# A change to a kernel

A Trainium2 kernel in raw Bass. Each change is traced through the code before it is run; then its result is given, and at the end why.

## The inputs

From the reference program:

~~~python
D_MODEL = 1024
BATCH = 1
SEQ = 1024
DEPTH = 1
HEAD_DIM = 64
ATTN_WIDTH = 3 * D_MODEL // 4
N_ATTN_HEADS = ATTN_WIDTH // HEAD_DIM
CONV_WIDTH = D_MODEL - ATTN_WIDTH
MIX_WIDTH = ATTN_WIDTH + CONV_WIDTH
IN_WIDTH = 4 * ATTN_WIDTH + 4 * CONV_WIDTH
CONV_K = 3
DILATED_PATTERNS = ((128, 1), (512, 4), (2048, 16))
BLOCK = 128
ROPE_THETA = 10000.0
NORM_EPS = 1e-6
N_MEM = 256
EPS = 1e-6
MLSTM_HEADS = 4
MLSTM_HEAD_DIM = D_MODEL // MLSTM_HEADS
MLSTM_DIM = MLSTM_HEADS * MLSTM_HEAD_DIM
MLSTM_CHUNK = 128
CONV_WIDTH_2 = 4
SGU_GROUPS = 8
SGU_GROUP_DIM = D_MODEL // SGU_GROUPS
SGU_DIM = SGU_GROUPS * SGU_GROUP_DIM
SGU_CHUNK = 128
N_BRANCH = 2
IN_WIDTHS = (2 * MLSTM_DIM, MLSTM_DIM, MLSTM_DIM, MLSTM_HEADS, MLSTM_HEADS, SGU_DIM, SGU_DIM, N_BRANCH * D_MODEL)
IN_DIM = sum(IN_WIDTHS)
SPLIT_POINTS = tuple(int(s) for s in np.cumsum(IN_WIDTHS)[:-1])
XATTN_HEADS = 4
XATTN_HEAD_DIM = D_MODEL // XATTN_HEADS
XATTN_DIM = XATTN_HEADS * XATTN_HEAD_DIM
def setup_inputs(seed=0):
    out = dict(first_inputs(seed))
    for name, value in second_inputs(seed + 1).items():
        if name != "x":
            out[name + "_2"] = value
    return out
def setup_inputs(seed=0):
    import zlib
    import numpy as np
    out = dict(_drawn_inputs(seed))
    spreads = {}
    factors = {'norm_post_g': 4.059,
     'norm_mix_g_2': 3.753,
     'b_gate_2': 8.0,
     'conv_b_2': 49.031,
     'mh_norm_g_2': 6.629,
     'sgu_norm_g_2': 8.0,
     'b_s_2': 5.117,
     'norm_x_g_2': 8.0,
     'norm_mem_g_2': 8.0,
     'norm_moe_g_2': 3.042,
     'b_rg_2': 34.19,
     'b_re_2': 19.67,
     'norm_f_g_2': 7.917}
    for name, (base, spread) in spreads.items():
        noise = np.random.default_rng([zlib.crc32(name.encode()), seed]).standard_normal(out[name].shape)
        drawn = base * np.exp(spread * noise) if base else spread * noise
        out[name] = __import__('jax').numpy.asarray(drawn.astype(out[name].dtype))
    for name, factor in factors.items():
        out[name] = (out[name] * factor).astype(out[name].dtype)
    return out
~~~

## The kernel

This version passes the check below. Parts that the changes do not touch are left out, as marked.

~~~python
from contextlib import ExitStack
import numpy as np
import concourse.bass as bass
from concourse import mybir
F32 = mybir.dt.float32
F32R = mybir.dt.float32r
I32 = mybir.dt.int32
U32 = mybir.dt.uint32
ALU = mybir.AluOpType
ACT = mybir.ActivationFunctionType
AX = mybir.AxisListType.X
P = 128
D = 1024
S = 1024
KC = D // P
NT = S // P
BANK = 512
EPS = 1e-6
NEG = -1e30
HD = 64
AW = 768
NH = AW // HD
CW = 256
SCALE = HD ** -0.5
MH, MD, MV = 4, 256, 257
NMEM = 256
NE, NG, EPG, FF = 32, 4, 8, 512
# ... lines 28 to 59 left out
        self.sem, self.n = ctx.enter_context(nc.semaphore(name)), 0
    def inc(self, ins, by=1):
# ... lines 62 to 64 left out
class Core:
# ... lines 66 to 72 left out
    def sem(self, name):
        self.in_use.append(self.nc.alloc_semaphore(name=name))
        return self.in_use[-1]
# ... lines 76 to 79 left out
    def const(self, name):
        return self.small[:, CONST_AT[name]:CONST_AT[name] + CONST_COLS[name]]
# ... lines 82 to 102 left out
class Weights:
# ... lines 104 to 121 left out
        end = min(i1 + 1, len(self.sources))
# ... lines 123 to 127 left out
    def load(self, sp, q0=0, q1=None):
        for q in range(q0, 2 * len(self.sources) if q1 is None else q1):
# ... lines 130 to 132 left out
            at, k0 = 0, KC // 2 * (q % 2)
# ... lines 134 to 138 left out
    def round_hi(self, engine, emit, n):
        w = self.sources[n // KC][1]
        q = n // (KC // 2)
        engine.wait_ge(self.raw_in[q % 2], self.landed[q])
        if n >= self.R:
            i, k = divmod(n - self.R, KC)
            if k == KC - 1:
                engine.wait_ge(self.done, self.last[i] + 1)
            else:
                engine.wait_ge(self.chunk_used, (KC - 1) * i + k + 1)
        emit(self.hi[:, n % self.R, 0:w], self.half(q, w)[:, n % (KC // 2), :]).then_inc(self.hi_done, 1)
    def take_lo(self, engine, emit, n):
        w = self.sources[n // KC][1]
        engine.wait_ge(self.hi_done, n + 1)
# ... lines 153 to 161 left out
    def before(self, act, g):
# ... lines 163 to 176 left out
def norm_transposed(c, tag, src, gain, hT, n_tiles=NT, keep=None, gain_row=None, plain=None, next_weights=None,
# ... lines 178 to 181 left out
    with ExitStack() as s:
# ... lines 183 to 186 left out
        ss = s.enter_context(nc.sbuf_tensor(f"{tag}_ss", [P, n_tiles], F32))
        rms = s.enter_context(nc.sbuf_tensor(f"{tag}_rms", [P, n_tiles], F32))
        rstd = s.enter_context(nc.sbuf_tensor(f"{tag}_rstd", [P, n_tiles], F32))
        eps = s.enter_context(nc.sbuf_tensor(f"{tag}_eps", [P, 1], F32))
# ... lines 191 to 193 left out
        turned, taken = c.sem(f"{tag}_turned"), c.sem(f"{tag}_taken")
# ... lines 195 to 205 left out
        with nc.Block() as block:
            @block.sync
            def _(sp):
                for t in range(n_tiles):
                    if t >= SLOTS:
                        sp.wait_ge(turned, t - SLOTS + 1)
# ... lines 212 to 232 left out
            def _(act):
                def round_hi(t):
                    act.wait_ge(taken, t + 1)
                    nc.scalar.activation(hT.hi[:, :, t * P:(t + 1) * P], full[:, t % 2, :, :], ACT.Copy
# ... lines 237 to 239 left out
                for t in range(n_tiles):
                    act.wait_ge(x_in[t % SLOTS], 16 * (t // SLOTS + 1))
                    c.astep(act, nc.scalar.activation(sq[:, :], x[:, t % SLOTS, :], ACT.Square, accum_out=ss[:, t:t + 1]))
                    nc.scalar.activation(rms[:, t:t + 1], ss[:, t:t + 1], ACT.Sqrt, scale=1.0 / D,
                                         bias=eps[:, :]).then_inc(rms_ready, 1)
                    if plain is None and t >= 2:
                        round_hi(t - 2)
                if plain is None:
# ... lines 248 to 250 left out
            def _(dve):
                nc.vector.memset(eps[:, :], EPS).then_inc(eps_ready, 1)
                def evacuate(t):
                    dve.wait_ge(turned, t + 1)
                    if plain is None and t >= 2:
                        dve.wait_ge(rest, t - 1)
                    out = plain[:, :, t * P:(t + 1) * P] if plain is not None else full[:, t % 2, :, :]
                    nc.vector.tensor_tensor(out, ps[:, t % 2, :].rearrange("p (k n) -> p k n", k=KC),
                                            g[:, :].unsqueeze(2).to_broadcast([P, KC, P]), ALU.mult).then_inc(taken, 1)
                def take_rest(t):
                    sl = slice(t * P, (t + 1) * P)
# ... lines 262 to 264 left out
                for t in range(n_tiles):
                    dve.wait_ge(rms_ready, t + 1)
                    c.vstep(dve, nc.vector.reciprocal(rstd[:, t:t + 1], rms[:, t:t + 1]))
                    if t >= 2:
                        dve.wait_ge(turned, t - 1)
                    nc.vector.tensor_scalar(diag[:, t % 2, :], c.const("ident"), rstd[:, t:t + 1], None, ALU.mult
                                            ).then_inc(diag_ready, 1)
                    if t == 0:
                        dve.wait_ge(g_in, 16 if keep is None else 32)
                    if keep is not None:
# ... lines 275 to 278 left out
                    if plain is None and t >= 3:
# ... lines 280 to 282 left out
                if plain is None and n_tiles >= 3:
                    take_rest(n_tiles - 3)
                evacuate(n_tiles - 1)
                if plain is None:
# ... lines 287 to 289 left out
            def _(pe):
# ... lines 291 to 298 left out
                for t in range(n_tiles):
# ... lines 300 to 305 left out
                    ins.then_inc(turned, 1)
# ... lines 307 to 323 left out
def matmul_groups(pe, weights, hT, ps, n_banks, span=None):
    for g in span or range(len(weights.groups)):
        i, kind, a, w, t = weights.groups[g]
# ... lines 327 to 329 left out
        for k in range(KC):
# ... lines 331 to 334 left out
            if kind == "rows":
                tok, col = slice(t * P, (t + 1) * P), slice(a, a + w)
# ... lines 337 to 339 left out
            else:
                tok, col = slice(t * w, (t + 1) * w), slice(a, a + P)
# ... lines 342 to 347 left out
        yield g
def first_weights(c, stack):
    w = c.io["w_in"]
    qk_cols, v_at, g_at, c_at = 2 * AW, 2 * AW, 3 * AW, 4 * AW
    sources, groups, at = [], [], {}
# ... lines 353 to 355 left out
    at["v"] = len(groups)
# ... lines 357 to 359 left out
    at["gate"] = len(groups)
    for a, wd in ((0, BANK), (BANK, AW - BANK)):
        for sub in range(wd // P):
            for half in range(2):
                at[len(groups)] = (a // P + sub, half)
                groups.append((len(sources), "cols", sub * P, BANK, half))
        sources.append(([by_rows(w, g_at + a, g_at + a + wd)], wd))
    at["conv"] = len(groups)
    for j in range(CW // P):
        for half in range(2):
            for kind in range(4):
                groups.append((len(sources), "cols", kind * P, BANK, half))
        sources.append(([by_rows(w, c_at + kind * CW + j * P, c_at + kind * CW + (j + 1) * P)
                         for kind in range(4)], BANK))
    weights = Weights(c, stack, "p1", sources, groups, R=11)
    weights.at = at
    return weights
def project_first(c, weights, hT, q_dram, k_dram, v_dram, mixT):
    nc, io = c.nc, c.io
    groups, at = weights.groups, weights.at
    n_qk, n_v, n_g = at["v"], at["gate"], at["conv"]
    v_rows = v_dram.rearrange("(t p) d -> t p d", p=P)
    NB = 4
    with ExitStack() as s:
# ... lines 384 to 403 left out
        NHB = BANK // HD
        def rows_of_v(m, wd):
            quarters = v_sb[:, m % 2, 0:2 * wd].rearrange("p (a q n) -> p a q n", q=4, n=HD)
            return quarters[:, :, 0:4:3, :], quarters[:, :, 1:3, :]
        with nc.Block() as block:
# ... lines 409 to 422 left out
            def _(pe):
                def turn(g):
# ... lines 425 to 427 left out
                    for j in range(BANK // P):
                        ins = pe.transpose(pt[:, g % 2, j * P:(j + 1) * P], rot[:, g % 2, j * P:(j + 1) * P],
                                           c.const("ident"))
# ... lines 431 to 435 left out
            def _(dve):
# ... lines 437 to 443 left out
                for g in range(n_qk):
# ... lines 445 to 448 left out
                    cb = cos[:, t, :].unsqueeze(1).to_broadcast([P, NHB, 32])
                    sb = sin[:, t, :].unsqueeze(1).to_broadcast([P, NHB, 32])
# ... lines 451 to 465 left out
                for g in range(n_qk, n_v):
# ... lines 467 to 469 left out
                    nc.vector.tensor_tensor(lo, ps[:, g % NB, 0:wd].rearrange("p (a e n) -> p a e n", e=2, n=HD),
                                            hi.bitcast(F32), ALU.subtract).then_inc(freed, 1)
                for j in range(CW // P):
# ... lines 473 to 481 left out
                    nc.vector.tensor_tensor(mixT[:, AW // P + j, :], cz[:, 0, :], cz[:, 3, :],
                                            ALU.mult).then_inc(conv_done, 1)
            @block.scalar
            def _(act):
                def keep(g):
# ... lines 487 to 490 left out
                    nc.scalar.activation(qk_hi[:, g % 2, :, :], pt[:, g % 2, :].rearrange("p (j n) -> p j n", j=4),
                                         ACT.Copy).then_inc(rot_hi, 1)
# ... lines 493 to 505 left out
                weights.before(act, 0)
                for g in range(n_qk):
                    weights.before(act, g + 1)
# ... lines 509 to 512 left out
                for g in range(n_qk, len(groups)):
                    i, kind, a, wd, t = groups[g]
                    if g > n_qk:
                        weights.before(act, g)
                    act.wait_ge(done, g + 1)
                    if g < n_v:
# ... lines 519 to 521 left out
                        nc.scalar.activation(rows_of_v(m, wd)[0],
                                             ps[:, g % NB, 0:wd].rearrange("p (a e n) -> p a e n", e=2, n=HD),
                                             ACT.Copy).then_inc(v_hi, 1)
                    elif g < n_g:
                        chunk, half = at[g]
                        ins = nc.scalar.activation(mixT[:, chunk, half * BANK:(half + 1) * BANK], ps[:, g % NB, :],
                                                   ACT.Silu)
                    else:
# ... lines 530 to 533 left out
                        ins = nc.scalar.activation(cz[:, which, half * BANK:(half + 1) * BANK], ps[:, g % NB, :],
                                                   ACT.Silu if which == 3 else ACT.Copy)
# ... lines 536 to 545 left out
def attention(c, q_dram, k_dram, v_dram, mixT, next_weights):
    nc, io = c.nc, c.io
    HALF = NT // 2
    ROWS, BLOCKS, GROUPS = NH * NT, NH * 12, NH * 2
    FIRST_ROWS, FIRST_BLOCKS = 4, 4
    def row(i):
        return divmod(i, NT)
    def group_of(n):
        h, r = divmod(n, 12)
        return (2 * h, r) if r < FIRST_BLOCKS else (2 * h + 1, r - FIRST_BLOCKS)
    def ends(n):
        if n < 0 or n >= BLOCKS:
# ... lines 558 to 560 left out
    def rows_before(g):
        return NT * (g // 2) + HALF * (g % 2) + HALF
    def first_column(g, j):
        return max(0, j - HALF * (g % 2)) * P
    def items():
        for i in range(HALF):
            yield "row", i
        for h in range(NH):
            for j in range(HALF):
                yield "row", NT * h + HALF + j
                yield "block", 12 * h + j
            for j in range(NT):
                if h + 1 < NH and j in (0, 2, 4):
# ... lines 574 to 588 stand in the diff
        tot = s.enter_context(nc.sbuf_tensor("att_tot", [P, 2, 2, BANK], F32))
# ... lines 590 to 607 stand in the diff
        with nc.Block() as block:
            @block.sync
            def _(sp):
                sp.dma_start(logc[:, :], c.const_dram("logc")).then_inc(logc_in, 16)
                for h in range(NH):
                    b, hp, at = h % 2, h // 2, slice(HD * (h % 2), HD * (h % 2) + HD)
                    if h >= 2:
                        sp.wait_ge(scored, NT * (h - 1))
                    for half in range(2):
                        to = slice(HD * half, HD * half + HD)
                        sp.dma_start(qs[to, b, :].bitcast(F32), q_dram[half, hp, at, :]).then_inc(qk_in[b], 16)
                        for part in range(2):
                            sp.dma_start(ks[to, b, part, :].bitcast(F32), k_dram[part, hp, at, :]
                                         ).then_inc(qk_in[b], 16)
                    if h >= 2:
                        sp.wait_ge(summed, 12 * (h - 1))
                    sp.dma_start(vs[:, b, :, :].bitcast(F32), v_dram[:, h * P:(h + 1) * P
                                                                    ].rearrange("(t p) d -> p t d", p=P)
                                 ).then_inc(v_in[b], 16)
                    if h == 1:
                        next_weights.load(sp, 0, 2)
                    if h == 5:
                        next_weights.load(sp, 2, 3)
                    if h == 8:
# ... lines 632 to 651 stand in the diff
                        h, r = divmod(n, 12)
                        if r in (9, 11) and 1 <= h <= 8:
                            m = 2 * (h - 1) + (r == 11)
                            next_weights.prepare(pool, m, m + 1)
            @block.tensor
            def _(pe):
                def scores(i):
                    h, a = row(i)
                    n = (a + 1) * P
                    if a == 0:
                        pe.wait_ge(qk_in[h % 2], 96 * (h // 2 + 1))
                    if i >= 2:
                        pe.wait_ge(maxed, i - 1)
                    for u in range(0, n, BANK):
                        m = min(BANK, n - u)
                        for part in range(2):
                            ins = pe.matmul(ps_s[:, i % 2, u:u + m], qs[:, h % 2, a * P:(a + 1) * P],
                                            ks[:, h % 2, part, u:u + m], start=(part == 0), stop=(part == 1))
# ... lines 670 to 684 stand in the diff
                    h, at = g // 2, first_column(g, j)
                    pe.wait_ge(lo_kept, n + 1)
                    if n % 12 == 0:
                        pe.wait_ge(v_in[h % 2], 16 * (h // 2 + 1))
                    if j == 0 and g >= 2:
                        pe.wait_ge(added, g - 1)
                    last = ends(n) is not None
                    pe.matmul(ps_o[:, g % 2, at:], vs[:, h % 2, j, :], pT_hi[:, n % 4, at:], start=(j == 0), stop=False)
                    pe.matmul(ps_o[:, g % 2, at:], vs[:, h % 2, j, :], pT_lo[:, n % 4, at:], start=False, stop=last
                              ).then_inc(summed, 1)
                scores(0)
                for kind, n in items():
# ... lines 697 to 702 stand in the diff
                        if 2 <= n < BLOCKS + 2:
                            values(n - 2)
            @block.vector
            def _(dve):
                dve.wait_ge(logc_in, 16)
                def maxes(i):
                    x, n = scores_of(i)
# ... lines 710 to 726 stand in the diff
                    dve.wait_ge(low_kept, g + 1)
                    if g >= 8:
# ... lines 729 to 744 stand in the diff
            def _(act):
# ... lines 746 to 760 stand in the diff
                    if g >= 2:
                        act.wait_ge(added, g - 1)
                    nc.scalar.activation(low[keep, g % 2, :], ps_o[other, g % 2, :], ACT.Copy).then_inc(low_kept, 1)
                late = None
                for kind, n in items():
# ... lines 766 to 771 stand in the diff
                        keep_low(ends(n - 3))
def out_weights(c, stack, tag, w, side=None):
    sources = [([by_chunks(w, n * BANK, (n + 1) * BANK)], BANK) for n in range(2)]
    return Weights(c, stack, tag, sources, [], R=2 * KC, pre=2 * KC, side=side)
def project_out(c, tag, weights, mT, src, dst, post_gain=None):
    nc = c.nc
    src_t, dst_t = src.rearrange("(t p) d -> t p d", p=P), dst.rearrange("(t p) d -> t p d", p=P)
    with ExitStack() as s:
        m = Split(nc, s, f"{tag}_m", [P, 2, KC, P])
        x = s.enter_context(nc.sbuf_tensor(f"{tag}_x", [P, 2, D], F32))
        y = s.enter_context(nc.sbuf_tensor(f"{tag}_y", [P, 2, D], F32))
        if post_gain is not None:
            sq = s.enter_context(nc.sbuf_tensor(f"{tag}_sq", [P, D], F32))
            g = s.enter_context(nc.sbuf_tensor(f"{tag}_g", [P, D], F32))
        ss = s.enter_context(nc.sbuf_tensor(f"{tag}_ss", [P, 3 * NT], F32))
        eps = s.enter_context(nc.sbuf_tensor(f"{tag}_eps", [P, 1], F32))
# ... lines 788 to 792 left out
        with nc.Block() as block:
            @block.sync
            def _(sp):
                if post_gain is not None:
# ... lines 797 to 828 left out
            def _(act):
                def round_hi(t):
                    if t >= 2:
                        act.wait_ge(done, t - 1)
                    nc.scalar.activation(m.hi[:, t % 2, :, :], mT[:, :, t * P:(t + 1) * P], ACT.Copy).then_inc(rounded, 1)
# ... lines 834 to 836 left out
                for t in range(NT):
# ... lines 838 to 840 left out
                    if post_gain is not None:
                        c.astep(act, nc.scalar.activation(sq[:, :], ps[:, t % 3, :], ACT.Square,
                                                          accum_out=ss[:, t:t + 1]))
                        nc.scalar.activation(ss[:, NT + t:NT + t + 1], ss[:, t:t + 1], ACT.Sqrt, scale=1.0 / D,
                                             bias=eps[:, :]).then_inc(rms_ready, 1)
            @block.vector
            def _(dve):
                nc.vector.memset(eps[:, :], EPS).then_inc(eps_ready, 1)
                if post_gain is not None:
                    dve.wait_ge(g_in, 16)
                for t in range(NT):
# ... lines 852 to 856 left out
                    if post_gain is None:
                        nc.vector.tensor_tensor(yt, ps[:, t % 3, :], x[:, t % 2, :], ALU.add).then_inc(y_ready, 1)
                    else:
                        dve.wait_ge(rms_ready, t + 1)
                        r = ss[:, 2 * NT + t:2 * NT + t + 1]
                        c.vstep(dve, nc.vector.reciprocal(r, ss[:, NT + t:NT + t + 1]))
                        c.vstep(dve, nc.vector.scalar_tensor_tensor(yt, ps[:, t % 3, :], r, g[:, :], ALU.mult, ALU.mult))
                        nc.vector.tensor_tensor(yt, yt, x[:, t % 2, :], ALU.add).then_inc(y_ready, 1)
def first_block(c, x, x1, q_dram, k_dram, v_dram):
    nc, io = c.nc, c.io
    with ExitStack() as s:
        mixT = s.enter_context(nc.sbuf_tensor("mixT", [P, KC, S], F32))
        with ExitStack() as s2:
# ... lines 870 to 872 left out
            project_first(c, weights, hT, q_dram, k_dram, v_dram, mixT)
        weights = out_weights(c, s, "o1", io["w_out"])
        attention(c, q_dram, k_dram, v_dram, mixT, weights)
        project_out(c, "o1", weights, mixT, x, x1, post_gain=io["norm_post_g"])
IF_AT, U_AT, SV_AT, GA_AT, GB_AT = 4 * D, 4 * D + 8, 5 * D + 8, 6 * D + 8, 7 * D + 8
V_AT, O_AT = 2 * D, 3 * D
def row_panels(w, at, panel0):
    sources = [([by_rows(w, at + n * BANK, at + (n + 1) * BANK)], BANK) for n in range(D // BANK)]
    groups = [(panel0 + n, "rows", 0, BANK, t) for n in range(D // BANK) for t in range(NT)]
    return sources, groups
def mixer_weights(c, stack):
    w = c.io["w_in_2"]
    sources, groups = [], []
    for at in (SV_AT, U_AT, GB_AT):
        a, b = row_panels(w, at, len(sources))
        sources, groups = sources + a, groups + b
    for n in range(D // BANK):
        for at in (O_AT, GA_AT):
            groups += [(len(sources), "rows", 0, BANK, t) for t in range(NT)]
            sources.append(([by_rows(w, at + n * BANK, at + (n + 1) * BANK)], BANK))
    a, b = row_panels(w, V_AT, len(sources))
    sources, groups = sources + a, groups + b
    for n in range(2 * D // BANK):
        for sub in range(BANK // P):
            groups += [(len(sources), "cols", sub * P, BANK, half) for half in range(2)]
# ... lines 898 to 900 left out
def spatial_gate(c, weights, hT, yb_dram):
# ... lines 902 to 907 left out
    with ExitStack() as s:
# ... lines 909 to 915 left out
        ss = s.enter_context(nc.sbuf_tensor("sgu_ss", [P, 2 * NT], F32))
        eps = s.enter_context(nc.sbuf_tensor("sgu_eps", [P, 1], F32))
# ... lines 918 to 925 left out
        with nc.Block() as block:
# ... lines 927 to 934 left out
            def _(pool):
# ... lines 936 to 938 left out
                with nc.allow_non_contiguous_dma(reason="1024 biases, once"):
                    pool.dma_start(bs[:, :].unsqueeze(2), io["b_s_2"].rearrange("g (t o) -> t g o", o=1)
# ... lines 941 to 956 left out
            def _(act):
                act.wait_ge(eps_ready, 1)
                weights.before(act, 0)
                for g in span:
                    i, kind, a, wd, t = groups[g]
                    n = i % 2
                    if g + 1 < span.stop:
                        weights.before(act, g + 1)
# ... lines 965 to 973 left out
                    if g < per and n == 1:
                        act.wait_ge(freed, g + 1)
                        c.astep(act, nc.scalar.activation(sq[:, :], sv[:, t, :], ACT.Square,
                                                          accum_out=ss[:, t:t + 1]))
                    if g == per - 1:
                        nc.scalar.activation(ss[:, NT:], ss[:, 0:NT], ACT.Sqrt, scale=1.0 / D,
                                             bias=eps[:, :]).then_inc(rms_ready, 1)
            @block.vector
            def _(dve):
                nc.vector.memset(eps[:, :], EPS).then_inc(eps_ready, 1)
                dve.wait_ge(small_in, 64)
                nc.vector.tensor_tensor(ws[:, :, :], ws[:, :, :], c.const("causal").unsqueeze(1).to_broadcast([P, 8, P]),
                                        ALU.mult).then_inc(ws_ready, 1)
                dve.wait_ge(rms_ready, 1)
                c.vstep(dve, nc.vector.reciprocal(ss[:, 0:NT], ss[:, NT:]))
# ... lines 989 to 998 left out
                for g in range(per, 3 * per + 1):
# ... lines 1000 to 1006 left out
                    if g > per:
                        i, kind, a, wd, t = groups[g - 1]
# ... lines 1009 to 1017 left out
def output_gate(c, weights, hT, og_dram):
# ... lines 1019 to 1023 left out
    with ExitStack() as s:
# ... lines 1025 to 1031 left out
        with nc.Block() as block:
# ... lines 1033 to 1049 left out
            def _(act):
                gates = 0
                weights.before(act, span.start)
                for g in span:
                    i, kind, a, wd, t = groups[g]
                    if g + 1 < span.stop:
                        weights.before(act, g + 1)
# ... lines 1057 to 1067 left out
            def _(dve):
                dve.wait_ge(bias_in, 32)
                gates = 0
                for g in span:
                    i, kind, a, wd, t = groups[g]
# ... lines 1073 to 1087 left out
def project_qkv(c, weights, hT, qk_dram, v_dram, maxima, carry, cols, decay):
# ... lines 1089 to 1096 left out
    with ExitStack() as s:
# ... lines 1098 to 1116 left out
        absd, expd, lnd = c.sem("ml_absd"), c.sem("ml_expd"), c.sem("ml_lnd")
        diffs, row_weights, turned = c.sem("ml_diffs"), c.sem("ml_weights"), c.sem("ml_turned")
        def by_chunk(r):
            return r.rearrange("p (c n) -> p c n", c=NT)
        with nc.Block() as block:
# ... lines 1122 to 1125 left out
            def _(pool):
                nc.gpsimd.memset(wif[:, :, :], 0.0).then_inc(wif_ready, 1)
                pool.wait_ge(wif_ready, 1)
                for k in range(2):
                    at = IF_AT + 4 * k
                    with nc.allow_non_contiguous_dma(reason="8 columns, once"):
                        pool.dma_start(wif[:, :, 32 * k:32 * k + 4], by_rows(w, at, at + 4)).then_inc(if_in, 16)
# ... lines 1133 to 1147 left out
            def _(pe):
                for g in matmul_groups(pe, weights, hT, ps, NB, span):
# ... lines 1150 to 1157 left out
                    if g == n_v:
# ... lines 1159 to 1166 left out
                        ins.then_inc(turned, 1)
            @block.scalar
            def _(act):
# ... lines 1170 to 1175 left out
                def row_step(g):
                    if g == g0 + 2:
                        act.wait_ge(absd, 1)
                        nc.scalar.activation(rows[:, R_T, :], rows[:, R_T, :], ACT.Exp, scale=-1.0).then_inc(expd, 1)
# ... lines 1180 to 1182 left out
                    if g == g0 + 10:
# ... lines 1184 to 1187 left out
                        nc.scalar.activation(dec[:, :], dec[:, :], ACT.Exp).then_inc(row_weights, 1)
                weights.before(act, g0)
                for g in span:
                    i, kind, a, wd, t = groups[g]
# ... lines 1192 to 1194 left out
                    if g < n_v:
# ... lines 1196 to 1198 left out
                        nc.scalar.activation(v_sb[:, slot, :], ps[:, g % NB, :], ACT.Copy).then_inc(freed, 1)
# ... lines 1200 to 1202 left out
                    else:
# ... lines 1204 to 1209 left out
                        nc.scalar.activation(z[:, j % 2, 3 + half * BANK:3 + (half + 1) * BANK], ps[:, g % NB, :],
                                             ACT.Copy).then_inc(freed, 1)
# ... lines 1212 to 1218 left out
            def _(dve):
# ... lines 1220 to 1228 left out
                dve.wait_ge(expd, 1)
# ... lines 1230 to 1247 left out
                before = m[:, 0:NT]
# ... lines 1249 to 1268 left out
                dve.wait_ge(turned, 1)
# ... lines 1270 to 1272 left out
def mlstm(c, qk_dram, v_dram, maxima, carry, cols, decay, og_dram, yb_dram, mT, next_weights):
    nc, io = c.nc, c.io
    og_t, yb_t = og_dram.rearrange("(t p) d -> t p d", p=P), yb_dram.rearrange("(t p) d -> t p d", p=P)
    R = MD ** -0.5
    with ExitStack() as s:
# ... lines 1278 to 1286 left out
        den = s.enter_context(nc.sbuf_tensor("ml_den", [P, 2], F32))
        ss = s.enter_context(nc.sbuf_tensor("ml_ss", [P, 3, MH], F32))
        eps = s.enter_context(nc.sbuf_tensor("ml_eps", [P, 1], F32))
# ... lines 1290 to 1306 left out
        with nc.Block() as block:
# ... lines 1308 to 1417 left out
            def _(dve):
# ... lines 1419 to 1460 left out
                def invert_rms(t):
# ... lines 1462 to 1464 left out
                    nc.vector.reciprocal(ss[:, 2, :], ss[:, 1, :]).then_inc(rstd_ready, 1)
# ... lines 1466 to 1487 left out
            def _(act):
                def exps(t):
                    act.wait_ge(e_pre, t + 1)
                    nc.scalar.activation(e[:, :, :], e[:, :, :], ACT.Exp, scale=-1.0).then_inc(e_exp, 1)
# ... lines 1492 to 1505 left out
                def keep_mixed(t):
                    act.wait_ge(m_turned, t + 1)
                    nc.scalar.activation(mT[:, :, t * P:(t + 1) * P], p_t[:, :].rearrange("p (k n) -> p k n", k=KC),
                                         ACT.Copy).then_inc(m_kept, 1)
# ... lines 1510 to 1512 left out
                for t in range(NT):
# ... lines 1514 to 1518 left out
                    for h in range(MH):
# ... lines 1520 to 1522 left out
                        c.astep(act, nc.scalar.activation(sq[:, :], hh[:, t % 2, h * MD:(h + 1) * MD], ACT.Square,
                                                          accum_out=ss[:, 0, h:h + 1]))
# ... lines 1525 to 1532 left out
def second_mixer(c, x1, x2, og, yb, qk_dram, v_dram):
    nc, io = c.nc, c.io
    with ExitStack() as s:
        maxima = s.enter_context(nc.sbuf_tensor("ml_maxima", [MH, S], F32))
        carry = s.enter_context(nc.sbuf_tensor("ml_carry", [MH, S], F32))
        cols = s.enter_context(nc.sbuf_tensor("ml_cols", [P, NT, 3, MH], F32))
# ... lines 1539 to 1563 left out
def memory_projections(c, weights, xT, mnT, qT, kT, v, y_slots=None):
    nc = c.nc
    keep = []
    for i, kind, a, wd, t in weights.groups:
# ... lines 1568 to 1576 left out
    with ExitStack() as s:
# ... lines 1578 to 1581 left out
        with nc.Block() as block:
# ... lines 1583 to 1599 left out
            def _(act):
                weights.before(act, 0)
                for g, (dst, n) in enumerate(keep):
                    weights.before(act, g + 1)
                    act.wait_ge(done, g + 1)
                    nc.scalar.activation(dst, ps[:, g % NB, 0:n], ACT.Copy).then_inc(freed, 1)
def memory_attention(c, qT, kT, v, oT, next_weights):
    nc = c.nc
    steps = [(h, half, t) for h in range(4) for half in range(2) for t in range(4)]
    N, R = len(steps), MD ** -0.5
    with ExitStack() as s:
        pr = s.enter_context(nc.sbuf_tensor("xa_p", [P, 3, NMEM], F32))
        pT = s.enter_context(nc.sbuf_tensor("xa_pT", [P, 2, 2, BANK], F32))
        mx = s.enter_context(nc.sbuf_tensor("xa_max", [P, 4, N], F32))
# ... lines 1614 to 1616 left out
        scored, maxed, expd, normed = (c.sem(f"xa_{n}") for n in ("scored", "maxed", "expd", "normed"))
        turned, kept, summed, out_kept = (c.sem(f"xa_{n}") for n in ("turned", "kept", "summed", "out_kept"))
        with nc.Block() as block:
# ... lines 1620 to 1626 left out
            def _(pe):
                def scores(i):
                    h, half, t = steps[i]
                    if i >= 3:
                        pe.wait_ge(expd, i - 2)
                    at = (4 * half + t) * P
# ... lines 1633 to 1636 left out
                def turn(i):
# ... lines 1638 to 1642 left out
                    ins.then_inc(turned, 1)
# ... lines 1644 to 1662 left out
            def _(dve):
                for i in range(N + 1):
# ... lines 1665 to 1669 left out
                    if i >= 1:
                        n = i - 1
                        dve.wait_ge(expd, n + 1)
# ... lines 1673 to 1676 left out
            def _(act):
# ... lines 1678 to 1683 left out
                for i in range(N + 4):
                    if i < N:
                        act.wait_ge(maxed, i + 1)
                        if i >= 3:
                            act.wait_ge(turned, i - 2)
                        nc.scalar.activation(pr[:, i % 3, :], ps[:, i % 3, 0:NMEM], ACT.Exp, bias=mx[:, 1, i:i + 1],
                                             scale=R, accum_out=mx[:, 2, i:i + 1]).then_inc(expd, 1)
                    if 2 <= i <= N + 1:
                        n = i - 2
                        q, t = divmod(n, 4)
                        act.wait_ge(turned, n + 1)
# ... lines 1695 to 1719 left out
def load_router(c, sp, wr, bias, w_in):
# ... lines 1721 to 1724 left out
    sp.dma_start(bias[:, 0:NG], io["b_rg_2"].partition_broadcast(P)).then_inc(w_in, 16)
    sp.dma_start(bias[:, NG:], io["b_re_2"].partition_broadcast(P)).then_inc(w_in, 16)
def route(c, pl, bias, expert_weights, gates, dest, slot_token, block_expert, n_blocks):
    nc = c.nc
    NR = NG + NE
    with ExitStack() as s:
# ... lines 1731 to 1739 left out
        be, nb = sb("be", [P, NBLK]), sb("nb", [P, 1])
# ... lines 1741 to 1746 left out
        pre, expd, chosen = c.sem("rt_pre"), c.sem("rt_expd"), c.sem("rt_chosen")
# ... lines 1748 to 1752 left out
        with nc.Block() as block:
# ... lines 1754 to 1758 left out
            def _(pe):
                pe.wait_ge(chosen, 1)
                pe.matmul(pk[:, 0, :, :], c.const("before"), oh[:, :, :], start=True, stop=True)
                pe.matmul(pn[:, 0, :, :], c.const("ones"), oh[:, :, :], start=True, stop=True).then_inc(ranked, 1)
# ... lines 1763 to 1767 left out
            def _(act):
                act.wait_ge(pre, 1)
                nc.scalar.activation(e4[:, :, :], e4[:, :, :], ACT.Exp).then_inc(expd, 1)
                act.wait_ge(pre, 2)
                nc.scalar.activation(v2[:, :], v2[:, :], ACT.Exp).then_inc(expd, 1)
            @block.vector
            def _(dve):
# ... lines 1775 to 1797 left out
                dve.wait_ge(expd, 1)
                step(V.tensor_reduce(pg[:, :], e4[:, :, :], AX, ALU.add))
                step(V.reciprocal(pg[:, :], pg[:, :]))
                dve.wait_ge(expd, 2)
# ... lines 1802 to 1847 left out
class ExpertWeights:
# ... lines 1849 to 1858 left out
    def load(self, sp, i, j, used=None):
        b = 2 * i + j
        at = slice(b, b + 1) if isinstance(b, int) else bass.ds(b, 1)
# ... lines 1862 to 1867 left out
def experts(c, weights, xn, y_slots, slot_token, n_blocks):
# ... lines 1869 to 1871 left out
    with ExitStack() as s:
# ... lines 1873 to 1915 left out
        with nc.Block() as block:
# ... lines 1917 to 1926 left out
            def _(pool):
                def gather(i, j):
                    b = 2 * i + j
                    at = slice(b, b + 1) if isinstance(b, int) else bass.ds(b, 1)
                    wait(pool, x_turned[j], i)
                    nc.gpsimd.tensor_copy(idx[:, j:j + 1], slot_token[:, at]).then_inc(idx_ready[j], 1)
# ... lines 1933 to 1986 left out
            def _(act):
# ... lines 1988 to 1991 left out
                def store(i, j):
                    b = 2 * i + j
                    at = slice(b, b + 1) if isinstance(b, int) else bass.ds(b, 1)
                    act.wait_ge(y_done[j], i + 1)
                    wait(act, y_out[j], 16 * i)
                    nc.scalar.activation(y[:, j, :], p_y[:, :], ACT.Copy).then_inc(y_ready[j], 1)
                    act.wait_ge(y_ready[j], i + 1)
                    act.dma_start(y_b[at].rearrange("e p n -> (e p) n"), y[:, j, :]).then_inc(y_out[j], 16)
# ... lines 2000 to 2086 left out
def mixture(c, x3, xn, y_slots, out):
    nc, io = c.nc, c.io
    with ExitStack() as s:
# ... lines 2090 to 2094 left out
        with ExitStack() as s1:
            weights = ExpertWeights(c, s1, block_expert)
            with ExitStack() as s2:
                bias = s2.enter_context(nc.sbuf_tensor("rt_bias", [P, NG + NE], F32))
# ... lines 2099 to 2114 left out
        return nc.dram_tensor(name, (rows, D), F32, kind="Internal").ap()
# ... lines 2116 to 2147 left out
~~~

## The check

Each version is built for the chip and then run in the instruction-level simulator with its race detector on. The run must end, and the outputs must be finite and agree with the reference within bounds. A version can fail by a data race, a semaphore race, a deadlock, NaN or inf, wrong values, a read of memory that it has not written, or a refusal by the build. The simulator fills memory that was never written with NaN and refuses most reads of bytes that still belong to an earlier tile.

## Change 1, to the kernel above

~~~diff
--- before.py
+++ after.py
@@ -574,15 +574,20 @@
                     for r in {0: (0, 1), 2: (2,), 4: (3,)}[j]:
                         yield "row", NT * (h + 1) + r
                 yield "block", 12 * h + FIRST_BLOCKS + j
+                if h % 2 == 1 and j in (1, 7):
+                    yield "sums", h - 1 + (j == 7)
         for n in range(BLOCKS, BLOCKS + 6):
             yield "block", n
+    turns = [(kind, n) for kind, n in items() if kind == "sums" or (kind == "block" and n < BLOCKS)]
+    turn_at = {item: m for m, item in enumerate(turns)}
+    def turns_of_blocks(n):
+        return turn_at["block", n - 1] + 1 if n else 0
     with ExitStack() as s:
         logc = s.enter_context(nc.sbuf_tensor("logc", [P, S], F32))
         qs = s.enter_context(nc.sbuf_tensor("att_q", [P, 2, S], F32R))
         ks = s.enter_context(nc.sbuf_tensor("att_k", [P, 2, 2, S], F32R))
         vs = s.enter_context(nc.sbuf_tensor("att_v", [P, 2, NT, P], F32R))
-        sc0 = s.enter_context(nc.sbuf_tensor("att_sc0", [P, HALF, S // 2], F32))
-        sc1 = s.enter_context(nc.sbuf_tensor("att_sc1", [P, HALF, S], F32))
+        sc = s.enter_context(nc.sbuf_tensor("att_sc", [P, NT * (NT + 1) // 2 * P], F32))
         pT_hi = s.enter_context(nc.sbuf_tensor("att_pT_hi", [P, 4, BANK], F32R))
         pT_lo = s.enter_context(nc.sbuf_tensor("att_pT_lo", [P, 4, BANK], F32R))
         low = s.enter_context(nc.sbuf_tensor("att_low", [P, 2, BANK], F32))
@@ -590,18 +595,30 @@
         nmx = s.enter_context(nc.sbuf_tensor("att_negmax", [P, ROWS], F32))
         den = s.enter_context(nc.sbuf_tensor("att_den", [P, ROWS], F32))
         rden = s.enter_context(nc.sbuf_tensor("att_rden", [P, ROWS], F32))
+        scales = s.enter_context(nc.sbuf_tensor("att_scales", [P, 2, BANK], F32))
         ps_s = s.enter_context(nc.psum_tensor("att_ps_s", [P, 2, S], F32))
         ps_t = s.enter_context(nc.psum_tensor("att_ps_t", [P, 2, BANK], F32))
         ps_o = s.enter_context(nc.psum_tensor("att_ps_o", [P, 2, BANK], F32))
         logc_in = c.sem("logc_in")
         qk_in, v_in = [c.sem(f"att_qk_in{b}") for b in range(2)], [c.sem(f"att_v_in{b}") for b in range(2)]
         scored, maxed, expd = c.sem("att_scored"), c.sem("att_maxed"), c.sem("att_expd")
-        inverted, scaled = c.sem("att_inverted"), c.sem("att_scaled")
+        inverted, scales_kept, scaled = c.sem("att_inverted"), c.sem("att_scales_kept"), c.sem("att_scaled")
         turned, hi_kept, lo_kept = c.sem("att_turned"), c.sem("att_hi_kept"), c.sem("att_lo_kept")
         summed, low_kept, added, gated = (c.sem(f"att_{n}") for n in ("summed", "low_kept", "added", "gated"))
         def scores_of(i):
             a = row(i)[1]
-            return (sc0[:, a, 0:(a + 1) * P] if a < HALF else sc1[:, a - HALF, 0:(a + 1) * P]), (a + 1) * P
+            at = a * (a + 1) // 2 * P
+            return sc[:, at:at + (a + 1) * P], (a + 1) * P
+        def sum_column(i):
+            h, a = row(i)
+            return NT * (2 * (h // 2) + a // HALF) + 2 * (a % HALF) + h % 2
+        def freed_turn(engine, m):
+            if m >= 2:
+                kind, n = turns[m - 2]
+                if kind == "block":
+                    engine.wait_ge(lo_kept, n + 1)
+                else:
+                    engine.wait_ge(scales_kept, n + 1)
         def halves(g):
             h = g // 2
             return slice(HD * (h % 2), HD * (h % 2) + HD), slice(HD * (1 - h % 2), HD * (1 - h % 2) + HD)
@@ -632,20 +649,20 @@
                         next_weights.load(sp, 3, 4)
             @block.gpsimd
             def _(pool):
-                def scale(i):
-                    x, n = scores_of(i)
-                    pool.wait_ge(inverted, i + 1)
-                    nc.gpsimd.tensor_scalar(x, x, rden[:, i:i + 1], None, ALU.mult).then_inc(scaled, 1)
+                def scale(d):
+                    cols = slice(BANK * (d % 2), BANK * (d % 2) + BANK)
+                    pool.wait_ge(scales_kept, d + 1)
+                    nc.gpsimd.tensor_tensor(mixT[:, d // 2, cols], scales[:, d % 2, :], mixT[:, d // 2, cols],
+                                            ALU.mult).then_inc(scaled, 1)
                 def gate(g):
                     hp, cols = g // 4, slice(BANK * (g % 2), BANK * (g % 2) + BANK)
                     pool.wait_ge(added, g + 1)
+                    pool.wait_ge(scaled, 2 * hp + g % 2 + 1)
                     nc.gpsimd.tensor_tensor(mixT[:, hp, cols], tot[:, hp % 2, g % 2, :], mixT[:, hp, cols],
                                             ALU.mult).then_inc(gated, 1)
-                before = [None, None]
                 for kind, n in items():
-                    if before[0] is not None:
-                        scale(before[0])
-                    before = [before[1], n if kind == "row" else None]
+                    if kind == "sums":
+                        scale(n)
                     if kind == "block":
                         if ends(n - 5) is not None and ends(n - 5) // 2 % 2 == 1:
                             gate(ends(n - 5))
@@ -670,15 +687,25 @@
                     ins.then_inc(scored, 1)
                 def turn(n):
                     g, j = group_of(n)
+                    m = turn_at["block", n]
                     if j == 0:
-                        pe.wait_ge(scaled, rows_before(g))
-                    if n >= 2:
-                        pe.wait_ge(lo_kept, n - 1)
+                        pe.wait_ge(expd, rows_before(g))
+                    freed_turn(pe, m)
                     for a in range(max(j, HALF * (g % 2)), HALF * (g % 2) + HALF):
                         r = a % HALF
                         x = scores_of(a)[0]
-                        ins = pe.transpose(ps_t[:, n % 2, r * P:(r + 1) * P], x[:, j * P:(j + 1) * P],
+                        ins = pe.transpose(ps_t[:, m % 2, r * P:(r + 1) * P], x[:, j * P:(j + 1) * P],
                                            c.const("ident"))
+                    ins.then_inc(turned, 1)
+                def spread_sums(d):
+                    m = turn_at["sums", d]
+                    pe.wait_ge(inverted, d + 1)
+                    freed_turn(pe, m)
+                    for r in range(HALF):
+                        at = NT * d + 2 * r
+                        ins = pe.matmul(ps_t[:, m % 2, r * P:(r + 1) * P],
+                                        rden[:, at:at + 2].unsqueeze(2).to_broadcast([P, 2, HD]), c.const("ident"),
+                                        start=True, stop=True)
                     ins.then_inc(turned, 1)
                 def values(n):
                     g, j = group_of(n)
@@ -697,6 +724,8 @@
                     if kind == "row":
                         if n + 1 < ROWS:
                             scores(n + 1)
+                    elif kind == "sums":
+                        spread_sums(n)
                     else:
                         if n < BLOCKS:
                             turn(n)
@@ -710,17 +739,19 @@
                     h, a = row(i)
                     dve.wait_ge(scored, i + 1)
                     if h >= 1:
-                        dve.wait_ge(turned, 12 * (h - 1) + (FIRST_BLOCKS if a < HALF else 12))
+                        dve.wait_ge(turned, turns_of_blocks(12 * (h - 1) + (FIRST_BLOCKS if a < HALF else 12)))
                     nc.vector.tensor_tensor_reduce(x, ps_s[:, i % 2, 0:n], logc[:, S - n:S], -SCALE, -NEG, ALU.add,
                                                    ALU.min, nmx[:, i:i + 1]).then_inc(maxed, 1)
-                def invert(i):
-                    dve.wait_ge(expd, i + 1)
-                    nc.vector.reciprocal(rden[:, i:i + 1], den[:, i:i + 1]).then_inc(inverted, 1)
+                def invert(d):
+                    at = slice(NT * d, NT * (d + 1))
+                    dve.wait_ge(expd, rows_before(2 * d + 2 - d % 2))
+                    nc.vector.reciprocal(rden[:, at], den[:, at]).then_inc(inverted, 1)
                 def take_lo(n):
                     g, j = group_of(n)
                     at = first_column(g, j)
                     dve.wait_ge(hi_kept, n + 1)
-                    nc.vector.tensor_tensor(pT_lo[:, n % 4, at:], ps_t[:, n % 2, at:], pT_hi[:, n % 4, at:].bitcast(F32),
+                    m = turn_at["block", n]
+                    nc.vector.tensor_tensor(pT_lo[:, n % 4, at:], ps_t[:, m % 2, at:], pT_hi[:, n % 4, at:].bitcast(F32),
                                             ALU.subtract).then_inc(lo_kept, 1)
                 def add(g):
                     keep, _ = halves(g)
@@ -729,16 +760,15 @@
                         dve.wait_ge(gated, 2 * (g // 4 - 2) + g % 2 + 1)
                     nc.vector.tensor_tensor(tot[keep, g // 4 % 2, g % 2, :], ps_o[keep, g % 2, :], low[keep, g % 2, :], ALU.add
                                             ).then_inc(added, 1)
-                late, before = None, [None, None]
+                late = None
                 for kind, n in items():
                     if kind == "row":
                         maxes(n)
                     if late is not None:
                         take_lo(late)
-                    if before[0] is not None:
-                        invert(before[0])
                     late = n if kind == "block" and n < BLOCKS else None
-                    before = [before[1], n if kind == "row" else None]
+                    if kind == "block" and n % 24 in (16, 22):
+                        invert(n // 24 * 2 + (n % 24 == 22))
                     if kind == "block" and ends(n - 4) is not None:
                         add(ends(n - 4))
             @block.scalar
@@ -746,15 +776,23 @@
                 def exps(i):
                     x, n = scores_of(i)
                     act.wait_ge(maxed, i + 1)
-                    nc.scalar.activation(x, x, ACT.Exp, bias=nmx[:, i:i + 1], scale=-1.0, accum_out=den[:, i:i + 1]
+                    at = sum_column(i)
+                    nc.scalar.activation(x, x, ACT.Exp, bias=nmx[:, i:i + 1], scale=-1.0, accum_out=den[:, at:at + 1]
                                          ).then_inc(expd, 1)
                 def keep_hi(n):
                     g, j = group_of(n)
                     at = first_column(g, j)
-                    act.wait_ge(turned, n + 1)
+                    m = turn_at["block", n]
+                    act.wait_ge(turned, m + 1)
                     if n >= 4:
                         act.wait_ge(summed, n - 3)
-                    nc.scalar.activation(pT_hi[:, n % 4, at:], ps_t[:, n % 2, at:], ACT.Copy).then_inc(hi_kept, 1)
+                    nc.scalar.activation(pT_hi[:, n % 4, at:], ps_t[:, m % 2, at:], ACT.Copy).then_inc(hi_kept, 1)
+                def keep_scales(d):
+                    m = turn_at["sums", d]
+                    act.wait_ge(turned, m + 1)
+                    if d >= 2:
+                        act.wait_ge(scaled, d - 1)
+                    nc.scalar.activation(scales[:, d % 2, :], ps_t[:, m % 2, :], ACT.Copy).then_inc(scales_kept, 1)
                 def keep_low(g):
                     keep, other = halves(g)
                     act.wait_ge(summed, 12 * (g // 2) + (FIRST_BLOCKS if g % 2 == 0 else 12))
@@ -766,6 +804,8 @@
                     if late is not None:
                         exps(late)
                     late = n if kind == "row" else None
+                    if kind == "sums":
+                        keep_scales(n)
                     if kind == "block" and n < BLOCKS:
                         keep_hi(n)
                     if kind == "block" and ends(n - 3) is not None:
~~~

### Trace

**1. Hunks, in order.**
- `items()` gains `"sums"` entries. `turns`, `turn_at` and `turns_of_blocks` number the users of `ps_t`. `sc0`/`sc1` become one `sc`.
- `scales` [P,2,512] and the semaphore `scales_kept` are new. `scores_of` indexes `sc`, `sum_column` gives the `den` column, and `freed_turn` picks the wait before a `ps_t` slot is reused.
- Pool: `scale(d)` multiplies `mixT` by `scales`; `gate` waits on `scaled`.
- PE: `turn` waits `expd` and uses slot `m % 2`; `spread_sums(d)` is a new matmul into `ps_t`.
- DVE: `maxes` has a new `turned` count, `invert(d)` takes eight columns, `take_lo` uses slot `m`.
- ACT: `den` column by `sum_column`, `keep_hi` slot `m`, new `keep_scales`.

**2. Arithmetic of the change.** Normalization moves from the probabilities to the output. For head h, row a, the column is `NT * (2 * (h // 2) + a // HALF) + 2 * (a % HALF) + h % 2`. Head 0, a=0 gives 0; head 1, a=0 gives 1; head 0, a=4 gives 8; head 11, a=7 gives 95. So d = 2·pair + half, and columns 8d+2r, 8d+2r+1 hold the even and odd head of token tile r.

The matmul's stationary operand is `rden[:, at:at + 2].unsqueeze(2).to_broadcast([P, 2, HD])`, 128 columns. With the identity moving, out[m,n] = rden[n, at + m//64]. Partitions 0–63 get the even head and 64–127 the odd one, which is the `halves` layout of `tot`. `mixT[:, d // 2, cols]` with half d%2 matches `gate`'s hp and g%2. Gate output is tot·(silu·rden), the same product. Each row's maximum exponent is 0, so den ≥ 1 and nothing overflows.

**3. Space and the packed `sc`.** Old: 4·512·4 + 4·1024·4 = 24,576 bytes per partition. New: 36·128·4 = 18,432, plus `scales` 4,096. The total falls. Row a starts at a(a+1)/2·128 with (a+1)·128 columns: a=7 covers 3584 to 4608, the end. Rows are disjoint, and `turn` reads only j ≤ a.

**4. Is `sc` overwritten early?** `maxes` waits `turns_of_blocks(12 * (h - 1) + (4 or 12))`. Row 8 needs block 3 turned: `turn_at` 3, count 4. Row 20 (h=2, a=4) needs block 23: blocks 0–23 plus sums 0 precede, so index 24, count 25. Sums 1, at index 25, is rightly not demanded. Rows a<4 are read only by the first four blocks of a head, and rows a≥4 only by the other eight. PE reads complete in order, so the count covers them.

**5. Are the exps finished before PE turns?** `pe.wait_ge(expd, rows_before(g))`: g=0 gives 4, g=1 gives 8, g=2 gives 12, g=23 gives 96. Rows enter `items()` in numeric order, so `expd` counts them in that order. Pool no longer touches x, so losing `scaled` here drops nothing. Block 0 follows row 4, at whose item ACT issues `exps(3)`; block 4 follows row 8, after `exps(7)`. No cycle there.

**6. `invert`.** DVE acts at n%24 = 16 and 22. Block 16 gives d=0, wait `rows_before(2)` = 12: heads 0 complete and head 1's rows 0–3. Block 22 gives d=1, wait `rows_before(3)` = 16. Block 136 gives d=10, wait 92; block 142 gives d=11, wait 96. Trailing blocks 144–149 have residues 0–5, so no extra call. The eight `den` columns are all written by those waits.

**7. `ps_t` slots through a sums turn.** Indices 16, 17, 18, 19, 20 are block 16, block 17, sums 0, block 18, block 19. Sums 0 uses bank 0 after `lo_kept >= 17`; that increment follows `hi_kept`, so both readers of bank 0 are done. Block 18 uses bank 1 after `lo_kept >= 18`. Block 19 uses bank 0 after `scales_kept >= 1`, its only reader. Could a reader use the old parity? `keep_hi`, `take_lo` and `keep_scales` all use `m % 2`, and wait `turned >= m + 1` directly or through `hi_kept`. No bank is shared between engines at once.

Four matmuls with `start=True, stop=True` go to one bank. The Trainium skill's PSUM page says such a start clears bits over the bank, not data, so disjoint columns that never accumulate survive.

**8. Does PE deadlock at sums 0?** It needs `inverted >= 1`, from DVE's block 16 item, and `lo_kept >= 17`, from `take_lo(16)` at DVE's block 17 item. Both need only `turn(16)`, issued earlier. Next, `turn(18)` needs `take_lo(17)`, emitted at DVE's sums item because `late` is still 17 there. `turn(19)` needs `keep_scales(0)` at ACT's sums item, before ACT's `keep_hi(18)`. Sums 1 after block 23 needs `inverted >= 2` from block 22. The last, sums 11 after block 143, has index 155, and nothing follows it in `turns`.

**9. `scales` and Pool.** `keep_scales(2)` waits `scaled >= 1`, so slot 0 is read before rewriting. `keep_scales(11)` waits 10, for `scale(9)`. Does Pool get there? `scale(0)` comes after block 17; `gate(2)` at block 20 needs `added >= 3` and `scaled >= 1`; `scale(1)` after block 23; `gate(3)` at block 28 needs 2. `gate(23)` at block 148 needs `scaled >= 12`, twelve scales in all. The wait also orders `gate`'s read of `mixT` after `scale`'s write on the same engine.

`prepare` could stall Pool at block 93 for the load issued after SP's h=8; SP's printed waits there are `scored` 56 and `summed` 84, reached by PE around block 85. PE's needs from Pool by then, such as scales and, through DVE's `add`, gates, all come earlier in Pool's order. `prepare`'s body is left out, but its place is unchanged.

**10. `tot` reuse.** `add(8)` waits `gated >= 1`, from `gate(2)`; the gate order and counts are unchanged.

**11. Operand legality.** `rden` is F32, and the identity already pairs with F32 x in `turn`. Stationary is 128 columns, moving 128, output 512 bytes within a bank. Pool's operands (`scales`, `mixT`) are SBUF; ACT evacuates PSUM. `reciprocal` takes [P,8] slices. A zero element step on the stationary operand: the Trainium skill's SBUF page encodes later dims as element steps and counts, which a step of 0 fits. It names no ban.

**12. Weighing.** No fault was found. The riskiest new access is PE reusing a `ps_t` bank after a sums turn, closed by `engine.wait_ge(scales_kept, n + 1)` in `freed_turn`. The remaining doubt is the builder's acceptance of the broadcast stationary operand. The version is expected to pass.

Verdict before the run: it passes the check (chance of passing: 85 in 100).

### Result

The version was refused by the build.

~~~text
AssertionError: matmul: the stationary operand (lhsT) lowers to [[96, 128], [1, 2], [0, 64]], which must be a [K, M] pattern with exactly one free dimension (got 3 dims including the partition dim); slice or rearrange lhsT so its free dims merge (the compiler back end: "RHS AP can only have one free dimension")
  line 915, in first_block: attention(c, q_dram, k_dram, v_dram, mixT, weights)
  line 673, in attention: @block.tensor
  line 728, in _: spread_sums(n)
  line 706, in spread_sums: ins = pe.matmul(ps_t[:, m % 2, r * P:(r + 1) * P],
~~~

## Trying a fix

The build refuses the stationary operand of the matmul in `spread_sums`. `rden` has `ROWS` = 96 columns, so `rden[:, at:at + 2].unsqueeze(2).to_broadcast([P, 2, HD])` is [96, 128], [1, 2], [0, 64]. The free steps 1 and 0 cannot merge, because step 1 would have to equal 64 times step 0. Step 11 of the trace considered only the zero step and missed the limit of one free dimension. One repair is to supply 128 plain columns per token tile, 64 copies of each head's reciprocal. `invert` can write them directly: eight inputs, each repeated `HD` times, fill `BANK` = 512 columns. One shared `rden` buffer keeps space below the old total, but `invert(d)` must then wait until the matmuls of `spread_sums(d - 1)` have read it. This keeps one matmul per tile and its PSUM layout.

~~~diff
--- before.py
+++ after.py
@@ -595,5 +595,5 @@
         nmx = s.enter_context(nc.sbuf_tensor("att_negmax", [P, ROWS], F32))
         den = s.enter_context(nc.sbuf_tensor("att_den", [P, ROWS], F32))
-        rden = s.enter_context(nc.sbuf_tensor("att_rden", [P, ROWS], F32))
+        rden = s.enter_context(nc.sbuf_tensor("att_rden", [P, BANK], F32))
         scales = s.enter_context(nc.sbuf_tensor("att_scales", [P, 2, BANK], F32))
         ps_s = s.enter_context(nc.psum_tensor("att_ps_s", [P, 2, S], F32))
@@ -703,7 +703,6 @@
                     freed_turn(pe, m)
                     for r in range(HALF):
-                        at = NT * d + 2 * r
                         ins = pe.matmul(ps_t[:, m % 2, r * P:(r + 1) * P],
-                                        rden[:, at:at + 2].unsqueeze(2).to_broadcast([P, 2, HD]), c.const("ident"),
+                                        rden[:, r * P:(r + 1) * P], c.const("ident"),
                                         start=True, stop=True)
                     ins.then_inc(turned, 1)
@@ -746,5 +745,8 @@
                     at = slice(NT * d, NT * (d + 1))
                     dve.wait_ge(expd, rows_before(2 * d + 2 - d % 2))
-                    nc.vector.reciprocal(rden[:, at], den[:, at]).then_inc(inverted, 1)
+                    if d >= 1:
+                        dve.wait_ge(turned, turn_at["sums", d - 1] + 1)
+                    nc.vector.reciprocal(rden[:, :].rearrange("p (e n) -> p e n", n=HD),
+                                         den[:, at].unsqueeze(2).to_broadcast([P, NT, HD])).then_inc(inverted, 1)
                 def take_lo(n):
                     g, j = group_of(n)
~~~

Each stationary slice is now 128 adjacent columns, so it has one free dimension. Column e·64 + n holds the reciprocal of sum e, which preserves the head layout. The reuse wait cannot deadlock: sums 0 precedes block 18 on PE, and DVE has already taken block 21 when `invert(1)` runs. Space is 18,432 + 4,096 + 2,048 bytes against the original 24,576 + 384. The remaining risks are the reciprocal's broadcast input and a fault that the refusal hid. Chance of passing: 88 in 100.

The patched version passed the check.

The patch cures the fault: the run, in the simulator and not on a chip, confirms that plain columns written by `invert` are accepted and give right values. It gives up the eight-column reciprocal and most of the saved space. The added wait was not tested alone, and already follows from `take_lo(21)` for d = 1. "considered only the zero step" is false: step 11 also says "Stationary is 128 columns". No other place needs mending.

## Why change 1 failed

The deciding rule, exactly one free dimension for this stationary operand, comes from the message, which also cites the compiler back end. Before the change the reciprocals never reached `pe.matmul`: Pool took `rden[:, i:i + 1]` as a per-partition scalar in `tensor_scalar`, so the rule did not apply to them. The shape was refused while the kernel was being built, before any order of events mattered.

On a chip. The build refuses this version, so no program exists and nothing reaches a chip.

The trace in hindsight. Step 11 went wrong: "the Trainium skill's SBUF page encodes later dims as element steps and counts, which a step of 0 fits. It names no ban." It left the number of free dims uncounted, treating the general layout of an operand as the rule for a stationary one and the absence of a ban as permission. Step 2 had already quoted the three-dim expression and counted only "128 columns". The printed stationary operands in `scores` and `values`, such as `qs[:, h % 2, a * P:(a + 1) * P]`, reduce to one free dim. Step 12 did name the broadcast operand as the remaining doubt, but still forecast a pass.

Step 11's "output 512 bytes" is right: 128 columns of 4 bytes. Step 8's "Both need only `turn(16)`" is too short: `invert(0)` also waits for `expd` at 12, and `keep_hi(16)`, on which `take_lo(16)` rests, also waits for `summed` at 13. PE issues `scores(11)` and `values(12)` earlier, so no deadlock follows. The ordering in steps 4 to 9 was not contradicted: the patched version keeps those waits and adds one on `turned` in `invert`.

To carry over. When a change gives a matmul without `perf_mode=DoubleRow` a new stationary operand, broadcast or not, write out its [step, count] pairs and check that the free dims merge into exactly one; a repeated pair such as [1, 2], [0, 64] does not merge, while the same values written out first as adjacent columns form a single free dim.
